# A change to a kernel

A Trainium2 kernel in raw Bass. Each change is traced through the code before it is run; then its result is given, and at the end why.

## The inputs

From the reference program:

~~~python
D_MODEL = 1024
BATCH = 1
SEQ = 512
DEPTH = 1
CHUNK = 64
MEM_LEN = 256
EPS = 1e-6
NEG = -1e30
FOX_HEAD_DIM = 64
D_FOX = 3 * D_MODEL // 4
FOX_HEADS = D_FOX // FOX_HEAD_DIM
Q_BLOCK = 128
D_S5 = 3 * D_MODEL // 4
S5_GROUP = 16
S5_GROUPS = D_S5 // S5_GROUP
S5_STATE = 64
D_MEM = D_MODEL // 2
MEM_HEADS = 4
MEM_HEAD_DIM = D_MEM // MEM_HEADS
N_BRANCH = 3
IN_SIZES = (D_FOX, D_FOX, D_FOX, FOX_HEADS, D_FOX,
            D_S5, D_S5,
            D_MEM, D_MEM,
            N_BRANCH * D_MODEL)
N_IN = sum(IN_SIZES)
DEPTH_2 = 2
HEAD_DIM = 64
A_Q_HEADS = 8
A_KV_HEADS = 2
B_GROUPS = ((128, 1), (512, 4), (2048, 16))
B_HEADS = 4
N_B = len(B_GROUPS)
D_FF = 4 * D_MODEL
GRID_W = 64
ROPE_THETA = 10000.0
A_Q_W = A_Q_HEADS * HEAD_DIM
A_KV_W = A_KV_HEADS * HEAD_DIM
B_W = B_HEADS * HEAD_DIM
IN_SIZES_2 = [A_Q_W, A_KV_W, A_KV_W] + [B_W] * (3 * N_B) + [D_MODEL, D_MODEL]
IN_W = sum(IN_SIZES_2)
IN_SPLITS = [int(v) for v in np.cumsum(IN_SIZES_2)[:-1]]
def setup_inputs(seed=0):
    out = dict(first_inputs(seed))
    for name, value in second_inputs(seed + 1).items():
        if name != "x":
            out[name + "_2"] = value
    return out
def setup_inputs(seed=0):
    import zlib
    import numpy as np
    out = dict(_drawn_inputs(seed))
    spreads = {}
    factors = {'g_norm': 8.0,
     'g_mem_norm': 8.0,
     'g_final': 2.84,
     'b_merge': 8.0,
     'lam_re': 64.0,
     'lam_im': 64.0,
     'log_step': 64.0,
     's5_b_re': 64.0,
     's5_b_im': 64.0,
     's5_c_re': 64.0,
     's5_c_im': 64.0,
     'b_glu': 8.0,
     'g_mix_2': 5.105,
     'q_norm_a_2': 8.0,
     'k_norm_a_2': 8.0,
     'q_norm_b_2': 8.0,
     'k_norm_b_2': 8.0}
    for name, (base, spread) in spreads.items():
        noise = np.random.default_rng([zlib.crc32(name.encode()), seed]).standard_normal(out[name].shape)
        drawn = base * np.exp(spread * noise) if base else spread * noise
        out[name] = __import__('jax').numpy.asarray(drawn.astype(out[name].dtype))
    for name, factor in factors.items():
        out[name] = (out[name] * factor).astype(out[name].dtype)
    return out
~~~

## The kernel

This version passes the check below. Parts that the changes do not touch are left out, as marked.

~~~python
import math
import numpy as np
import concourse.bass as bass
from concourse import mybir
F32 = mybir.dt.float32
F32R = mybir.dt.float32r
I32 = mybir.dt.int32
ALU = mybir.AluOpType
ACT = mybir.ActivationFunctionType
AX_X = mybir.AxisListType.X
P = 128
SEQ = 512
# ... lines 13 to 29 left out
LAYERS = 2
# ... lines 31 to 43 left out
        self.sem = sem
        self.total = 0
class Stage:
    def __init__(self, K, entry, tensor_entry):
        self.K = K
# ... lines 49 to 55 left out
    def part(self, on_engine, name, f):
        @on_engine
        def _(e):
            for sem, value in self.entry[name].values():
                if self.K.seen[name].get(sem.name, 0) < value:
# ... lines 61 to 82 left out
    def sig(self, name):
        if name not in self.signals:
            self.signals[name] = Signal(self.nc.alloc_semaphore(name))
        return self.signals[name]
# ... lines 87 to 94 left out
        for engine, signal in last.items():
# ... lines 96 to 148 left out
def plan_slabs(K, T):
    halves = 0
    K.first = {}
    def add(name, w, rows, col0, cols, split=True, part=None):
# ... lines 153 to 158 left out
            K.first.setdefault(name, len(K.slabs))
            if split:
                K.half_of[len(K.slabs)] = halves
                halves += n // P
            K.slabs.append((ap, (rows[1] - rows[0]) // P, n, split))
    K.ada_after = {}
    K.ada_slab = {}
    n_ada = [0, 0]
    def ada(l):
        i = n_ada[l]
        if i == 24:
            return
        n_ada[l] += 1
        last = len(K.slabs) - 1
        key = (last, 1) if K.slabs[last][3] else (last, None)
        K.ada_after[key] = len(K.slabs)
        K.ada_slab[len(K.slabs)] = (l, i)
        K.done[len(K.slabs)] = (K.sig("ada_scaled").sem, l * 24 + i + 1)
        add(f"ada{l}{i}", T["w_ada_2"][l], (0, D), 0, 6 * D, False, part=i)
    def add_ada(name, w, rows, col0, cols, l):
        for c in range(cols // SLAB_W):
            add(name, w, rows, col0, cols, part=c)
            ada(l)
    w = T["w_in"][0]
    dm = (0, D)
    add("u", w, dm, O_U, 768)
    for i in range(3):
        add(f"glu_z{i}", T["w_glu"][0], (0, 768), 0, 768, False, part=i)
        add(f"glu_g{i}", w, dm, O_GS, 768, part=i)
    ada(0)
    add("f", w, dm, O_F, SLAB_W)
    add("q", w, dm, O_Q, 768)
    add("k", w, dm, O_K, 768)
    add("v", w, dm, O_V, 768)
    add_ada("gf", w, dm, O_GF, 768, 0)
    add("mk", T["w_mem_kv"][0], dm, 0, 512, False)
    add("mv", T["w_mem_kv"][0], dm, 512, 512, False)
    add_ada("qm", w, dm, O_QM, 512, 0)
    add_ada("gm", w, dm, O_GM, 512, 0)
    for mp in range(4):
        for b, (pw, rows) in enumerate((("w_proj_fox", 768), ("w_proj_s5", 768), ("w_proj_mem", 512))):
            add(f"merge{mp}{b}g", w, dm, O_GL + D * b, D, part=mp)
            add(f"merge{mp}{b}p", T[pw][0], (0, rows), 0, D, False, part=mp)
            ada(0)
    add_ada("out", T["w_out"][0], dm, 0, D, 0)
    for l in range(LAYERS):
        w2 = T["w_in_2"][l]
        add(f"qkv{l}", w2, dm, 0, 3072)
        for mp in range(4):
            add(f"m{l}{mp}ga", w2, dm, 3072, D, part=mp)
            add(f"m{l}{mp}pa", T["w_branch_a_2"][l], (0, 512), 0, D, False, part=mp)
            add(f"m{l}{mp}gb", w2, dm, 4096, D, part=mp)
            add(f"m{l}{mp}pb", T["w_branch_b_2"][l], (0, 256), 0, D, False, part=mp)
        add(f"out{l}", T["w_out_2"][l], dm, 0, D)
        for what, kg in FF_ORDER:
            for c in range(4):
                if what == 1:
                    add(f"ff1{l}{kg}{c}", T["w_ff1_2"][l], dm, 0, FF, part=4 * kg + c)
                else:
                    add(f"ff2{l}{kg}{c}", T["w_ff2_2"][l], (D * kg, D * kg + D), 0, D, part=c)
                if l + 1 < LAYERS:
                    ada(l + 1)
    if n_ada != [24, 24]:
        raise ValueError(f"slabs of ada: {n_ada}")
def ada_chain(K, e, slab):
    l, i = K.ada_slab[slab]
    n = l * 24 + i
    nc = K.nc
    w = K.slot(slab)
    acc = K.ada_acc[:, n % 2, :]
    K.slab_here(e, slab)
    if n >= 2:
        e.wait_ge(K.sig("ada_summed").sem, n - 1)
    K.link(e, "dve_step", nc.vector.tensor_scalar(acc, w[:, 0, :], K.c_act[:, 0:1], None, ALU.mult))
    for k in range(1, KD):
        x = nc.vector.scalar_tensor_tensor(acc, w[:, k, :], K.c_act[:, k:k + 1], acc, ALU.mult, ALU.add)
        if k < KD - 1:
            K.link(e, "dve_step", x)
    x.then_inc(K.sig("ada_scaled").sem, 1)
def ada_sum(K, pe, slab):
    l, i = K.ada_slab[slab]
    n = l * 24 + i
    pe.wait_ge(K.sig("ada_scaled").sem, n + 1)
    if n >= 2:
        pe.wait_ge(K.sig("ada_taken").sem, n - 1)
    for c in range(2):
        ins = K.nc.tensor.matmul(K.ps[:, 7, 2 * (n % 2) + c:2 * (n % 2) + c + 1], K.ada_acc[:, n % 2, c * P:(c + 1) * P],
                                 K.ones[:, 0:1], start=True, stop=True)
    ins.then_inc(K.sig("ada_summed").sem, 1)
def ada_take(K, e, slab):
    l, i = K.ada_slab[slab]
    n = l * 24 + i
    e.wait_ge(K.sig("ada_summed").sem, n + 1)
    K.nc.vector.tensor_tensor(K.ada[:, l, 2 * i:2 * i + 2], K.ps[:, 7, 2 * (n % 2):2 * (n % 2) + 2],
                              K.b_ada[l][:, 2 * i:2 * i + 2], ALU.add).then_inc(K.sig("ada_taken").sem, 1)
def tiles_stage(K, tiles, banks, act=None, dve=None, act_on=None, after=None, entry=None, arriving=None):
    nc, ps = K.nc, K.ps
    made, taken, between = (K.sig(s) for s in ("tile_made", "tile_taken", "act_to_dve"))
    m0, t0, b0 = made.total, taken.total, between.total
    after = after or {}
    N = len(tiles)
    final = {}
    for n, t in enumerate(tiles):
        for m in t:
            if m[5] is not None:
                final[m[5]] = n
                K.weight_used(m[5], made.sem, m0 + n + 1)
    ada = {}
    for key, n in final.items():
        if key in K.ada_after:
            ada.setdefault(max(n - 2, 0), []).append(K.ada_after[key])
    if ada and dve is None:
        raise ValueError("ada's slabs belong to stages in which VectorE takes the tiles")
    bufs = (7 if ada else 8) // banks
    both = act is not None and dve is not None
    on = [n for n in range(N) if act_on is None or act_on(n)]
    acted = lambda n: sum(1 for x in on if x <= n)
    def view(n):
        b = (n % bufs) * banks
        return ps[:, b:b + banks, :]
    with K.stage(entry, arriving and arriving[2]) as block:
# ... lines 280 to 286 stand in the diff
                if n in after:
                    pe.wait_ge(taken.sem, t0 + after[n] + 1)
                out = view(n)
                for j, (bank, rows, cols, lhsT, rhs, key, start, stop) in enumerate(t):
                    if n == 0 and arriving is not None and j % 3 == 0:
                        pe.wait_ge(arriving[0].sem, arriving[1] + j // 3 + 1)
                    if key is not None and key not in seen:
                        seen.add(key)
                        K.weight_here(pe, key)
                    if rhs is None:
                        ins = nc.tensor.transpose(out[0:rows, bank, cols:cols + lhsT.shape[0]], lhsT,
                                                  K.ident[0:lhsT.shape[0], 0:lhsT.shape[0]])
# ... lines 299 to 308 stand in the diff
            def _(e):
                for j, n in enumerate(on if both else range(N)):
                    e.wait_ge(made.sem, m0 + n + 1)
                    if both and j >= 4:
                        e.wait_ge(taken.sem, t0 + on[j - 4] + 1)
                    act(e, n, view(n)).then_inc((between if both else taken).sem, 1)
# ... lines 315 to 332 stand in the diff
    if both:
        between.total += len(on)
        K.close(scalar=between)
    n_ada = sum(len(x) for x in ada.values())
    K.sig("ada_taken").total += n_ada
    K.close(tensor=made, vector=taken)
    if n_ada:
        K.close(ada=K.sig("ada_taken"))
def products(bank, rows, cols, pairs, key):
    return [(bank, rows, cols, a, b, key, i == 0, i == len(pairs) - 1) for i, (a, b) in enumerate(pairs)]
def column_tiles(K, slab0, n_tiles, kt, rhs, n=SEQ, bank=0):
    out = []
    for m in range(n_tiles):
        s = slab0
        for _ in range(m // 2):
            s = K.next_slab(s)
        c = (m % 2) * P
        if K.slabs[s][3]:
            hi, lo = K.half(s, m % 2)
            rh, rl = rhs
            pairs = [p for k in range(kt) for p in ((hi[:, k, :], rh[:, k, 0:n]), (hi[:, k, :], rl[:, k, 0:n]),
                                                    (lo[:, k, :], rh[:, k, 0:n]))]
            out.append(products(bank, P, (0, n), pairs, (s, m % 2)))
        else:
            w = K.slot(s)
            out.append(products(bank, P, (0, n), [(w[:, k, c:c + P], rhs[:, k, 0:n]) for k in range(kt)], (s, None)))
    return out
def token_tiles(K, slab, x):
    hi, lo = K.whole(slab)
    xh, xl = x
    out = []
    for t in range(TT):
        pairs = [p for k in range(KD) for p in ((xh[:, k, t * P:(t + 1) * P], hi[:, k, :]),
                                                (xl[:, k, t * P:(t + 1) * P], hi[:, k, :]),
                                                (xh[:, k, t * P:(t + 1) * P], lo[:, k, :]))]
        out.append(products(0, P, (0, SLAB_W), pairs, (slab, 2)))
    return out
def add_square(K, e, m, first, sq):
    x = K.xT[:, m, :]
    if first:
        return K.nc.vector.tensor_tensor(K.sums, x, x, ALU.mult)
    K.link(e, "dve_step", K.nc.vector.tensor_tensor(sq, x, x, ALU.mult))
    return K.nc.vector.tensor_tensor(K.sums, K.sums, sq, ALU.add)
def rms_stage(K, src, n, gain, dst, shift=None, summed=False):
    nc, v = K.nc, K.nc.vector
    K.rms_count += 1
    sq = K.region(f"sq{K.rms_count}", [P, 2, SEQ], 49152)
    rt = K.region(f"root{K.rms_count}", [P, 2, SEQ], 53248)
    tmp = K.region(f"normed{K.rms_count}", [P, 2, SEQ], 57344)
    root_, rstd = rt[:, 0, 0:n], rt[:, 1, 0:n]
    pair = isinstance(dst, tuple)
    ready, used, root, scaled, high, low = (K.sig(s) for s in (
        "square_ready", "square_used", "root_ready", "norm_scaled", "norm_high", "norm_low"))
    r0, u0, o0, s0, h0, l0 = ready.total, used.total, root.total, scaled.total, high.total, low.total
    with K.stage() as block:
        KS = 1 if summed else KD
        @block.scalar
        def _(e):
            for k in range(0 if summed else KD):
                if k >= 2:
                    e.wait_ge(used.sem, u0 + k - 1)
                nc.scalar.activation(sq[:, k % 2, 0:n], src[:, k, 0:n], ACT.Square).then_inc(ready.sem, 1)
            e.wait_ge(used.sem, u0 + KS)
            nc.scalar.activation(root_, K.ps[:, 0, 0:n], ACT.Sqrt, bias=K.eps[:, 0:1],
                                 scale=1.0 / D).then_inc(root.sem, 1)
            if pair:
                for k in range(KD):
                    e.wait_ge(scaled.sem, s0 + k + 1)
                    nc.scalar.activation(dst[0][:, k, 0:n], tmp[:, k % 2, 0:n], ACT.Identity,
                                         bias=0.0 if shift is None else shift[:, k:k + 1]).then_inc(high.sem, 1)
        @block.tensor
        def _(pe):
            for k in range(KS):
                if not summed:
                    pe.wait_ge(ready.sem, r0 + k + 1)
                nc.tensor.matmul(K.ps[:, 0, 0:n], K.ones, K.sums[:, 0:n] if summed else sq[:, k % 2, 0:n],
                                 start=(k == 0), stop=(k == KS - 1)).then_inc(used.sem, 1)
        @block.vector
        def _(e):
            def low_part(k):
# ... lines 413 to 436 left out
    K.close(tensor=used)
    before = dict(K.last)
    K.close(scalar=root, vector=scaled)
# ... lines 440 to 442 left out
        K.close(scalar=high, vector=low)
    return low, l0, before
def attention_stage(K, units):
    nc, ps = K.nc, K.ps
    names = ("scores_made", "max_made", "exp_made", "probs_made", "probs_turned", "turned_copied", "values_made",
             "values_copied")
    S, M, X, Q, T, C, V, N = (K.sig(s) for s in names)
    s0, mm0, x0, q0, t0, c0, v0, n0 = (g.total for g in (S, M, X, Q, T, C, V, N))
# ... lines 451 to 464 left out
    with K.stage() as block:
        @block.tensor
        def _(pe):
            for i in range(U + LAG + 1):
# ... lines 469 to 490 left out
                if 0 <= u < U:
                    un = units[u]
                    pe.wait_ge(C.sem, c0 + u + 1)
                    if u >= 2:
                        pe.wait_ge(N.sem, n0 + u - 1)
# ... lines 496 to 519 left out
        def _(e):
            for i in range(U + LAG + 2):
# ... lines 522 to 545 left out
                if 0 <= u < U:
                    un = units[u]
                    e.wait_ge(V.sem, v0 + u + 1)
                    nc.vector.tensor_copy(un["out"], o_view(u)[un["rows"]]).then_inc(N.sem, 1)
    for g in (S, M, X, Q, T, C, V, N):
        g.total += U
    K.close(tensor=V, scalar=C, vector=N)
# ... lines 553 to 575 left out
def s5_stages(K, T):
# ... lines 577 to 603 left out
    X = R("X", [P, G3, NC5], base + 8192)
# ... lines 605 to 618 left out
    before = dict(K.last)
# ... lines 620 to 741 left out
    K.close(vector=ready, tensor=turned, scalar=acted, loads=K.sig("u_stored"))
    for third in range(G5 // G3):
        s5_third(K, third, dict(pow_re=pow_re, pow_im=pow_im, angle8=angle8, mag8=mag8, C1=C1, C2=C2, bb1=bb1,
                                bb2=bb2, W=W, Bk=Bk, BkT=BkT, TT5=TT5, pad=pad, U=U, X=X, cosj=cosj, sinj=sinj,
                                rho=rho, t1=t1))
# ... lines 747 to 767 left out
    K.close(vector=gd, scalar=ga)
# ... lines 769 to 788 left out
    tiles_stage(K, tiles, 2, act=glu_act, dve=glu_dve)
# ... lines 790 to 796 left out
    ps = K.ps
# ... lines 798 to 910 left out
    K.close(vector=dv, tensor=pe_, scalar=ac, loads=ys)
# ... lines 912 to 943 left out
    K.close(loads=ld, vector=K.sig("eps_set"))
# ... lines 945 to 952 left out
    tiles_stage(K, tiles, 1, dve=take)
    col = lambda name, n, off=0: K.cols[:, 0, at[name] + off:at[name] + off + n]
    K.g_norm, K.g_mem_norm, K.g_final = col("g_norm", 8), col("g_mem_norm", 8), col("g_final", 8)
    K.s5_d = col("s5_d", 6)
    K.g_mix = [col("g_mix_2", 8, 8 * l) for l in range(LAYERS)]
    K.g_mlp = [col("g_mlp_2", 8, 8 * l) for l in range(LAYERS)]
    K.c_col = col("c_2", 8)
    K.b_ada = [K.cols[:, 1, 48 * l:48 * l + 48] for l in range(LAYERS)]
# ... lines 961 to 971 left out
    K.close(vector=ha, scalar=si)
# ... lines 973 to 985 left out
    tiles_stage(K, tiles, 1, act=f_act)
# ... lines 987 to 1012 left out
    K.close(vector=sm, scalar=ln)
# ... lines 1014 to 1019 left out
    tiles_stage(K, tiles, 1, act=qk_act)
    K.close(loads=K.sig("forget_rows"))
# ... lines 1022 to 1027 left out
    tiles_stage(K, tiles, 1, dve=v_dve)
    K.probs = R("fox_probs", [P, 4, SEQ], 61440)
    K.turned = R("fox_turned", [P, 2, SEQ], 69632)
# ... lines 1031 to 1049 left out
    tiles_stage(K, column_tiles(K, K.first[slab], n_tiles, KD, K.hT), 1, act=act, dve=dve)
# ... lines 1051 to 1072 left out
    tiles_stage(K, tiles, 1, dve=dve)
    K.probs = R("mem_probs", [P, 4, SEQ], 40960)
    K.turned = R("mem_turned", [P, 2, SEQ], 49152)
# ... lines 1076 to 1112 left out
    tiles_stage(K, merge_tiles(K, branches, 4, names), 2, act=act, dve=dve)
# ... lines 1114 to 1116 left out
    K.y_s5 = R("y_s5", [P, 6, SEQ], 87552)
    K.y_fox = R("y_fox", [P, 6, SEQ], 75264)
    K.y_mem = R("y_mem", [P, 4, SEQ], 67072)
# ... lines 1120 to 1128 left out
    K.close(store=sv)
    fox_stages(K, T)
    memn = R("memn", [P, 2, D], 8192)
    K.memT = R("memT", [P, KD, MEM], 24576)
# ... lines 1133 to 1139 left out
    K.close(loads=ml)
# ... lines 1141 to 1145 left out
    K.close(back=sr)
# ... lines 1147 to 1151 left out
    K.sums = R("squares_summed", [P, SEQ], 97664)[:, :]
# ... lines 1153 to 1159 left out
    rms_stage(K, K.xT, SEQ, K.g_final, xq, summed=True)
# ... lines 1161 to 1174 left out
    K.close(vector=pv, scalar=pa)
# ... lines 1176 to 1189 left out
    before = dict(K.last)
# ... lines 1191 to 1208 left out
    K.close(vector=td)
# ... lines 1210 to 1297 left out
    K.tok, K.pairs, K.av, K.bv = tok, pairs, av, bv
    K.close(tensor=MA, scalar=VT, vector=DO)
def layer(K, T, l):
# ... lines 1301 to 1303 left out
    ada = K.ada[:, l, :]
# ... lines 1305 to 1307 left out
    with K.stage() as block:
        @block.vector
        def _(e):
            for i, (at, g) in enumerate(((8, K.g_mix[l]), (32, K.g_mlp[l]))):
                v.scalar_tensor_tensor(gains[:, i, :], ada[:, at:at + 8], 1.0, g, ALU.add, ALU.mult)
            v.tensor_scalar(gains[:, 2, :], ada[:, 16:24], 0.5, None, ALU.mult).then_inc(ga.sem, 1)
# ... lines 1314 to 1323 left out
    K.close(vector=ga)
    arriving = rms_stage(K, K.xT, SEQ, gains[:, 0, :], K.hT, shift=ada[:, 0:8], summed=l > 0)
# ... lines 1326 to 1340 left out
    tiles_stage(K, tiles, 1, dve=lambda e, n, ps: v.tensor_copy(turn[n][1], ps[:, 0, :]))
    K.probs = R(f"probs_a{l}", [P, 4, SEQ], 22528)
    K.turned = R(f"turned_a{l}", [P, 2, SEQ], 76800)
# ... lines 1344 to 1361 left out
    K.close(loads=ml)
    K.probs = R(f"probs_b{l}", [P, 3, 768], 22528)
    K.turned = R(f"turned_b{l}", [P, 2, 768], 0)
# ... lines 1365 to 1384 left out
    K.sums = R(f"squares_summed{l}", [P, SEQ], 97664)[:, :]
# ... lines 1386 to 1390 left out
    arriving = rms_stage(K, K.xT, SEQ, gains[:, 1, :], K.hT, shift=ada[:, 24:32], summed=True)
    hid = [R(f"hidden_{x}{l}", [P, 2, KD, SEQ], i * 32768, F32R) for i, x in enumerate(("high", "low"))]
    rel = R(f"relu{l}", [P, 4, SEQ], 65536)
    tiles, place, after, ended, made = [], [], {}, {}, 0
# ... lines 1395 to 1406 left out
    def ff_dve(e, n, ps):
        what, q, m, j = place[n]
        if what == 2:
            x = residual(m, ps, ada[:, 40:48])
# ... lines 1411 to 1419 left out
    tiles_stage(K, tiles, 1, act=ff_act, dve=ff_dve, act_on=lambda n: place[n][0] == 1, after=after,
                arriving=arriving)
def turn_back_stage(K):
    v = K.nc.vector
    K.xo = K.region("xo", [P, TT, D], 0)
# ... lines 1425 to 1429 left out
    tiles_stage(K, tiles, 1, dve=lambda e, n, ps: v.tensor_copy(K.xo[:, n // 2, (n % 2) * 512:(n % 2 + 1) * 512],
                                                                ps[:, 0, :]))
# ... lines 1432 to 1439 left out
def build(nc, T, out):
    K = Kit(nc)
    K.const = nc.alloc_sbuf_tensor("const", [P, 3 * P + 64], F32)
    K.ident, K.ones, K.swap = (K.const[:, i * P:(i + 1) * P] for i in range(3))
    K.counts = K.const[:, 3 * P:3 * P + 64]
    K.cols = nc.alloc_sbuf_tensor("cols", [P, 2, P], F32)
    K.eps = nc.alloc_sbuf_tensor("eps", [P, 1], F32)
    K.one = K.ones[:, 0:1]
    K.b_forget = nc.alloc_sbuf_tensor("b_forget_col", [FOX_H, 1], F32)
    K.half_b_glu = nc.alloc_sbuf_tensor("half_b_glu", [P, 6], F32)
    K.half_b_merge = nc.alloc_sbuf_tensor("half_b_merge", [P, 24], F32)
    K.c_act = nc.alloc_sbuf_tensor("c_act", [P, KD], F32)
    K.ada = nc.alloc_sbuf_tensor("ada", [P, LAYERS, 48], F32)
    K.ada_acc = nc.alloc_sbuf_tensor("ada_acc", [P, 2, SLAB_W], F32)
    K.gains = nc.alloc_sbuf_tensor("gains", [P, 3, KD], F32)
    K.rowsum = nc.alloc_sbuf_tensor("rowsum", [P, 4], F32)
    K.rowrec = nc.alloc_sbuf_tensor("rowrec", [P, 4], F32)
    K.small = nc.alloc_sbuf_tensor("small", [P, 2, 4, 16], F32)
    K.negmax = nc.alloc_sbuf_tensor("negmax", [P, 4], F32)
    K.rowmax = nc.alloc_sbuf_tensor("rowmax", [P, 4], F32)
    K.xT = nc.alloc_sbuf_tensor("xT", [P, KD, SEQ], F32)
    K.hT = tuple(nc.alloc_sbuf_tensor(f"hT_{x}", [P, KD, SEQ], F32R) for x in ("high", "low"))
    K.ring = nc.alloc_sbuf_tensor("ring", [P, SLOTS, SLAB], F32)
    K.ring_hi, K.ring_lo = (nc.alloc_sbuf_tensor(f"ring_{x}", [P, 2, KD, SLAB_W], F32R) for x in ("high", "low"))
    K.ps = nc.alloc_psum_tensor("ps", [P, 8, 512], F32)
    base = (nc.sbuf_base + 63) // 64 * 64
    K.scratch_u = nc.dram_tensor("scratch_u", (768, SEQ), F32, kind="Internal").ap()
    K.scratch_y = nc.dram_tensor("scratch_y", (768, SEQ), F32, kind="Internal").ap()
    def region(name, shape, offset, dtype=F32):
        return nc.alloc_sbuf_tensor_at(name, shape, dtype, offset=base + offset)
    K.region = region
    plan_slabs(K, T)
    with nc.Block(no_gpsimd_drain=True) as block:
        K.block = block
# ... lines 1474 to 1518 left out
def kernel(**inputs):
# ... lines 1520 to 1525 left out
    for name, value in data.items():
        a = np.ascontiguousarray(value)
        arrays[f"in_{name}_dram"] = a
        T[name] = nc.dram_tensor(f"in_{name}_dram", a.shape, mybir.dt.from_np(a.dtype), kind="ExternalInput").ap()
# ... lines 1530 to 1533 left out
~~~

## The check

Each version is built for the chip and then run in the instruction-level simulator with its race detector on. The run must end, and the outputs must be finite and agree with the reference within bounds. A version can fail by a data race, a semaphore race, a deadlock, NaN or inf, wrong values, a read of memory that it has not written, or a refusal by the build. The simulator fills memory that was never written with NaN and refuses most reads of bytes that still belong to an earlier tile. The race detector takes semaphore waits and drains, with what follows from them, as order. Queue order serves between TensorE's matmuls and transposes, except in the row-tile case below; on another engine it does not order a compute instruction's write after an earlier compute instruction's read, whatever the distance. It also counts as data races, when nothing orders them, two engines on one PSUM bank and 32-partition quadrant, reads included; two matmuls from different row tiles of one tiling mode into one bank and quadrant; and two Pool instructions in which different Q7 cores both read or both write the same 16 partitions, the cores being counted from each operand's start partition. A wait on an engine's compute instruction covers its earlier compute instructions. Most reads of SBUF or PSUM bytes last written under another tensor's name are refused, padding included.

## Change 1, to the kernel above

~~~diff
--- before.py
+++ after.py
@@ -280,7 +280,6 @@
         @block.tensor
         def _(pe):
             seen = set()
-            pending = []
             for n, t in enumerate(tiles):
                 if n >= bufs:
                     pe.wait_ge(taken.sem, t0 + n - bufs + 1)
@@ -299,10 +298,9 @@
                     else:
                         ins = nc.tensor.matmul(out[0:rows, bank, cols[0]:cols[1]], lhsT, rhs, start=start, stop=stop)
                 ins.then_inc(made.sem, 1)
-                for s in pending:
+                for s in ada.get(n - 2, []):
                     ada_sum(K, pe, s)
-                pending = ada.get(n, [])
-            for s in pending:
+            for s in ada.get(N - 2, []) + ada.get(N - 1, []):
                 ada_sum(K, pe, s)
         if act is not None:
             @block.scalar
@@ -315,18 +313,16 @@
         if dve is not None:
             @block.vector
             def _(e):
-                pending = []
                 for n in range(N):
                     e.wait_ge(made.sem, m0 + n + 1)
                     if both:
                         e.wait_ge(between.sem, b0 + acted(n))
                     dve(e, n, view(n)).then_inc(taken.sem, 1)
-                    for s in pending:
+                    for s in ada.get(n - 2, []):
                         ada_take(K, e, s)
-                    pending = ada.get(n, [])
-                    for s in pending:
+                    for s in ada.get(n, []):
                         ada_chain(K, e, s)
-                for s in pending:
+                for s in ada.get(N - 2, []) + ada.get(N - 1, []):
                     ada_take(K, e, s)
     made.total += N
     taken.total += N
~~~

### Trace

1. Hunks in order.
Hunk 1 removes `pending = []` on the TensorE side; it touches no buffer.
Hunk 2 replaces the one-tile lag of `ada_sum`. After tile n the sums of `ada.get(n - 2, [])` are issued, and after the loop those of `ada.get(N - 2, []) + ada.get(N - 1, [])`. It touches PSUM bank 7 (columns `2 * (n % 2)` and the next), `K.ada_acc`, and the semaphores `ada_scaled`, `ada_taken` and `ada_summed`.
Hunk 3 does the same to `ada_take` on VectorE. After `dve(e, n, ...)` come the takes of `ada[n-2]`, then the chains of `ada[n]`, and after the loop the last takes. It touches bank 7, `K.ada` and `ada_taken`. `ada_chain` keeps its tile.

2. Is every slab summed and taken exactly once? For N >= 3 the loop serves keys 0 to N-3 and the tail serves N-2 and N-1. For N = 2 the loop asks for keys -2 and -1, which are empty, and the tail asks for 0 and 1. For N = 1 the tail asks for -1 and 0. No key is missed or doubled. Keys come from `max(n - 2, 0)` with n at most N-1, so for N >= 3 the largest key is N-3 and the tail lists are empty. The totals `n_ada` stay right.

3. Do the counted waits still meet their own increments? `ada_summed` rises only in `ada_sum`, and `ada_taken` only in `ada_take`. Each is issued on one engine, walking the keys in the same ascending order on both sides as before. The counts `n + 1` and `n - 1` keep their meaning.

4. Keys for a plain column stage, the gate slabs of `add_ada("gf", w, dm, O_GF, 768, 0)`. There are three split slabs of two 128-column tiles each, so N = 6. The after-key is `(last, 1)`, the second tile of each slab, so the final tiles are 1, 3 and 5. Then `max(n - 2, 0)` gives keys 0, 1 and 3. One slab precedes this stage (the lone `ada(0)` after the glu slabs, n = 0), so call these A (n = 1, key 0), B (n = 2, key 1) and C (n = 3, key 3). With one bank a tile, `bufs = (7 if ada else 8) // banks` is 7. The stage must pass a `dve`, since otherwise "ada's slabs belong to stages in which VectorE takes the tiles" is raised.

5. Streams after the change, on this stage.
TensorE: tile 0, tile 1, tile 2, sum A, tile 3, sum B, tile 4, tile 5, sum C.
VectorE: dve 0, chain A; dve 1, chain B; dve 2, take A; dve 3, take B, chain C; dve 4; dve 5, take C.
Before the change VectorE ran dve 0, chain A, dve 1, take A, chain B. Take A therefore moved from before chain B to after it.

6. Can this deadlock? Chain C waits `ada_summed` >= 2, which is sum A after TensorE tile 2; dve 3 has already needed tile 3, so sum A has been reached in the queue. Chain B waits for `ada_summed` >= 1, the earlier stage's sum. Take A needs sum A, which needs chain A, and that is earlier on VectorE. Sum B needs chain B (no take in front of it) and `ada_taken` >= 1. Tile 2's weights precede slab B and slab C in the order of `K.slabs`, so no load that tile 2 needs lies behind chain C. Nothing circular shows. The loading loop itself is left out.

7. Is `K.ada_acc` safe? Two buffers alternate by `n % 2`. Chain C (n = 3) rewrites buffer 1, last read by sum A (n = 1), and `e.wait_ge(K.sig("ada_summed").sem, n - 1)` with value 2 covers sum A. That closes it.

8. What now orders take A against sum B? Both touch bank 7. Take A reads `K.ps[:, 7, 2:4]` on VectorE over 128 partitions. Sum B writes `K.ps[:, 7, 0:1]` and `K.ps[:, 7, 1:2]` on TensorE, again over 128 partitions. The columns differ, but the Trainium skill's PSUM page says that a TensorE write and a VectorE read in one bank and quadrant collide even at disjoint columns, and that the guard must go by bank and quadrant.

9. Look for an edge from take A to sum B. The waits in `ada_sum` for n = 2 are `ada_scaled` >= 3 and `ada_taken` >= 1. The first is met by chain B, which covers VectorE work up to chain B: dve 0, chain A, dve 1. Take A is not among it, since it now comes after dve 2. The second is met by the take of slab 0 from the earlier stage; take A would be count 2. So neither wait covers take A.

10. Could tile 3, in front of sum B on TensorE, supply the edge? `if n >= bufs` is false for 3 against 7. An `after` wait arises only where a stage passes that dictionary. The weight waits concern slab loads and their halves, and the printed releases are `made` (TensorE) and `ada_scaled`, neither of which follows take A. No printed wait on TensorE before sum B depends on take A.

11. Could the opposite order, sum B before take A, be forced? Take A waits `ada_summed` >= 2, met by sum A alone; sum B makes it 3. So neither direction is ordered. In the old stream chain B stood after take A, and the `ada_scaled` wait carried the order. The new lag removed it.

12. Other pairs. B to C: take B at tile 3 stands before chain C, and sum C waits for `ada_scaled` >= 4, so that pair is covered. Spacing of two tiles is safe in general; spacing of one is not. The keys 0 and 1 recur at the start of the "out" stage and of other stages with a slab after every weight slab, so the gap repeats. The merge tiles' order is left out and not needed.

13. Weighing. Slab counts, semaphore counts, `ada_acc` reuse and progress hold up. The fault is the unordered pair on bank 7: the VectorE read of take A against the TensorE write of sum B. It follows from the waits, whatever the actual timing, and a detector that orders by waits should report it in the first stage that has slabs at keys 0 and 1. Values would probably still be right in simulation. The forecast is a data race as a PSUM bank conflict.

Verdict before the run: it fails with a data race (chance of passing: 5 in 100).

### Result

The version failed with a data race.

~~~text
PsumBankConflict: PSUM bank conflict (core 0): PE WRITE(ps) and the earlier DVE READ(ps) both use PSUM bank 7, partitions 0-31, and nothing orders them: the earlier instruction is DVE instruction #561 and engine PE is only synchronized with DVE instructions through #558.
Prior Instruction I-3902 : DVE TensorTensor wait:S[ada_summed]>=2 out=[dt.float32@ada_set+2:[[96, 128], [1, 2]]] in=[dt.float32@ps_set+3586:[[4096, 128], [1, 2]], dt.float32@cols_set+130:[[256, 128], [1, 2]]] op=AluOpType.add  update:S[ada_taken]++1
Current Instruction I-3773 :  PE Matmult wait:S[ada_taken]>=1 out=[dt.float32@ps_set+3584:[[4096, 128], [1, 1]]] in=[dt.float32@const_set+128:[[448, 128], [1, 1]], dt.float32@ada_acc_set:[[512, 128], [1, 128]]] start_tensor_calc=True stop_tensor_calc=True tile_size=(128, 128) tile_position=(0, 0) 
~~~

## Trying a fix

Steps 8, 9 and 11 found this: take A is DVE I-3902 (`wait:S[ada_summed]>=2`, `ps_set+3586`) and sum B is PE I-3773 (`S[ada_taken]>=1`, `ps_set+3584`), synchronized only through #558, not #561. Each sum must wait for the preceding take, in `ada_sum`, which serves every stage.

~~~diff
--- before.py
+++ after.py
@@ -240,6 +240,6 @@
     n = l * 24 + i
     pe.wait_ge(K.sig("ada_scaled").sem, n + 1)
-    if n >= 2:
-        pe.wait_ge(K.sig("ada_taken").sem, n - 1)
+    if n >= 1:
+        pe.wait_ge(K.sig("ada_taken").sem, n)
     for c in range(2):
         ins = K.nc.tensor.matmul(K.ps[:, 7, 2 * (n % 2) + c:2 * (n % 2) + c + 1], K.ada_acc[:, n % 2, c * P:(c + 1) * P],
~~~

Waiting for `n` takes orders sum n after take n - 1, while take n already waits for sum n, so bank 7 alternates strictly. Sum B follows tile 3; take A needs only sum A, chain B and `dve` 2, so no cycle shows there. The risk is a stage with three slabs at one key and another at the next, where a chain could precede a needed take; the printed slab spacing makes that unlikely, though the merge order is left out. Chance of passing: 90 in 100.

The patched version passed the check.

The run confirms that the patched version passes; it was not run on a chip. The patch cures the fault in every stage, since all sums pass through `ada_sum`. It keeps the two-tile lag and gives up only a sum that runs ahead of the preceding take. Every sum needs that order, but not every sum needs the new wait for it: by step 12, sum C was already covered by `ada_scaled` >= 4. The stall that the try names needs only four successive slabs at two neighbouring keys, however they are split, because chain n waits for sum n - 2, which now waits for take n - 3. The order of the merge tiles is left out, so it is the run reaching its end that shows that no stage stalls in this way. The code shows no other place to mend.

## Why change 1 failed

The deciding rule, engines kept apart by bank and quadrant, stands in the check and in the Trainium skill's PSUM page. Before the change VectorE issued take n - 1 before chain n wherever the two slabs had different keys, so the `ada_scaled` wait of sum n covered that take. That page measured such collisions even at disjoint columns, with error 1004 and wrong data in the read, less of it for smaller reads. A run on a chip is open to this whenever the two accesses overlap in time.

The trace in hindsight. Steps 8 and 9 decided it, on the orders laid out in step 5, and they hold. Step 10 rested partly on the left-out weight waits; the message settles that nothing there orders the pair. Step 6 left the loading loop open. The failing version stopped at the conflict, so its progress was not run to the end; the patched version, with one wait more, did end. The remark in step 13 that values would probably be right was not tested on the failing version. No second fault showed.

To carry over. When a change delays the read that empties a shared PSUM bank, recount which wait of the next TensorE write covers that read, since a wait on a neighbouring instruction may have covered it only through queue position. Count by bank and quadrant, not by the alternating columns.
